# A change to a kernel

A Trainium2 kernel in Tile for eight cores. Each change is traced through the code before it is run; then its result is given, and at the end why.

## The inputs

From the reference program:

~~~python
D_MODEL = 2048
BATCH = 1
SEQ = 256
DEPTH = 2
CHUNK = 64
N_MIXERS = 2
D_FF = 4 * D_MODEL
NORM_EPS = 1e-6
HGRN_EXPAND = 128
HGRN_HEADS = D_MODEL // HGRN_EXPAND
HGRN_DF = HGRN_HEADS * HGRN_EXPAND
HGRN_DV = D_MODEL // HGRN_HEADS
GLA_HEADS = 4
GLA_KEY_DIM = D_MODEL // 2
GLA_VALUE_DIM = D_MODEL
GLA_DK = GLA_KEY_DIM // GLA_HEADS
GLA_DV = GLA_VALUE_DIM // GLA_HEADS
GLA_GATE_RANK = 16
GLA_GATE_NORMALIZER = 16.0
N_HGRN_LAYERS = (DEPTH + 1) // 2
N_GLA_LAYERS = DEPTH // 2
kernel_name = "hybrid_hgrn2_gla_sqrelu_sandwich"
_drawn_inputs = setup_float32
def setup_float32(seed: int = 0) -> dict:
    key = jax.random.key(0)
    ks = jax.random.split(key, 20)
    nrm = lambda k, shape, s: jax.random.normal(k, shape, jnp.float32) * s
    gain = lambda k, shape: 1.0 + 0.02 * jax.random.normal(k, shape, jnp.float32)
    hgrn_in = 3 * HGRN_DF + D_MODEL
    gla_in = 2 * GLA_KEY_DIM + 2 * GLA_VALUE_DIM + GLA_GATE_RANK
    return {
        "x": jax.random.normal(ks[0], (BATCH, SEQ, D_MODEL), jnp.float32),
        "norm_mix_pre": gain(ks[1], (DEPTH, D_MODEL)),
        "norm_mix_post": gain(ks[2], (DEPTH, D_MODEL)),
        "norm_mlp_pre": gain(ks[3], (DEPTH, D_MODEL)),
        "norm_mlp_post": gain(ks[4], (DEPTH, D_MODEL)),
        "hgrn_w_in": nrm(ks[5], (N_HGRN_LAYERS, D_MODEL, hgrn_in), D_MODEL ** -0.5),
        "hgrn_lb_logits": nrm(ks[6], (DEPTH + 1, HGRN_DF), 0.1),
        "hgrn_norm": gain(ks[7], (N_HGRN_LAYERS, HGRN_DV)),
        "hgrn_w_out": nrm(ks[8], (N_HGRN_LAYERS, D_MODEL, D_MODEL), D_MODEL ** -0.5),
        "gla_w_in": nrm(ks[9], (N_GLA_LAYERS, D_MODEL, gla_in), D_MODEL ** -0.5),
        "gla_w_gk": nrm(ks[10], (N_GLA_LAYERS, GLA_GATE_RANK, GLA_KEY_DIM), GLA_GATE_RANK ** -0.5),
        "gla_b_gk": nrm(ks[11], (N_GLA_LAYERS, GLA_KEY_DIM), 0.1),
        "gla_norm": gain(ks[12], (N_GLA_LAYERS, GLA_DV)),
        "gla_w_out": nrm(ks[13], (N_GLA_LAYERS, D_MODEL, D_MODEL), D_MODEL ** -0.5),
        "mlp_w_up": nrm(ks[14], (DEPTH, D_MODEL, D_FF), D_MODEL ** -0.5),
        "mlp_w_down": nrm(ks[15], (DEPTH, D_FF, D_MODEL), D_FF ** -0.5),
    }
def setup_float32(seed=0):
    import zlib
    import numpy as np
    out = dict(_drawn_inputs(seed))
    spreads = {}
    factors = {'norm_mlp_pre': 2.724,
     'norm_mlp_post': 3.076,
     'hgrn_lb_logits': 6.56,
     'gla_norm': 44.984,
     'norm_mix_post': 2.803,
     'hgrn_norm': 2.83,
     'gla_b_gk': 3.546}
    for name, (base, spread) in spreads.items():
        noise = np.random.default_rng([zlib.crc32(name.encode()), seed]).standard_normal(out[name].shape)
        drawn = base * np.exp(spread * noise) if base else spread * noise
        out[name] = __import__('jax').numpy.asarray(drawn.astype(out[name].dtype))
    for name, factor in factors.items():
        out[name] = (out[name] * factor).astype(out[name].dtype)
    return out
def setup_inputs():
    return {k: jnp.asarray(v).astype(jnp.bfloat16) for k, v in setup_float32(0).items()}
~~~

## The kernel

This version passes the check below. Parts that the changes do not touch are left out, as marked.

~~~python
import math
import numpy as np
import ml_dtypes
import concourse.bass as bass
import concourse.tile as tile
from concourse.masks import make_identity
from concourse import mybir
ALL = ("core_a", "core_b", "hbm")
F32 = mybir.dt.float32
BF16 = mybir.dt.bfloat16
A = mybir.AluOpType
ACT = mybir.ActivationFunctionType
ET = mybir.EngineType
D = 2048
KT = 16
# ... lines 16 to 18 left out
LEVELS = [1, 2, 4, 8, 16, 32, 64]
CLIP = -40.0
# ... lines 21 to 34 left out
    for li, s in enumerate(LEVELS):
# ... lines 36 to 42 left out
def kernel(tc, ins, outs):
# ... lines 44 to 50 left out
    with es:
        P = es.enter_context(tc.sbuf_pool(name="persist", bufs=1))
        W = es.enter_context(tc.tile_pool(name="wts", bufs=1))
        T = es.enter_context(tc.tile_pool(name="tmp", bufs=2))
        PS = es.enter_context(tc.psum_pool(name="psum", bufs=1))
        es.enter_context(tc.manual_schedule(engines={ET.PE, ET.SP}))
        def mm_bank(name="mm"):
            return PS.tile([128, 512], F32, name=name, tag="mm", bufs=4)
        def att_bank(name="att"):
            return PS.tile([128, 512], F32, name=name, tag="att", bufs=3)
        def st_bank(name="st"):
            return PS.tile([128, 512], F32, name=name, tag="st", bufs=1)
        x = ins["x"]
        xin = []
        for hf in range(2):
# ... lines 66 to 68 left out
        identb = P.tile([128, 128], BF16, name="identb")
        make_identity(nc, identb[:])
        nw = P.tile([128, 128], BF16, name="nw")
        for n, key in enumerate(("norm_mix_pre", "norm_mix_post", "norm_mlp_pre", "norm_mlp_post")):
            eng = nc.sync if n == 0 else nc.gpsimd
            eng.dma_start(out=nw[n * 32:(n + 1) * 32, :], in_=ins[key][:, :].rearrange("l (k p) -> (l k) p", p=128))
        misc = P.tile([128, 128], BF16, name="misc")
        nc.vector.memset(misc[:], 0.0)
        nc.gpsimd.dma_start(out=misc[0:6, :], in_=ins["hgrn_lb_logits"][:, :].rearrange("l (h p) -> (l h) p", p=128))
        nc.gpsimd.dma_start(out=misc[6:7, :], in_=ins["hgrn_norm"][:, :])
        nc.gpsimd.dma_start(out=misc[7:9, :], in_=ins["gla_norm"][:, :].rearrange("o (h p) -> (o h) p", p=128))
        nc.gpsimd.dma_start(out=misc[9:11, :], in_=ins["gla_b_gk"][:, :].rearrange("o (h p) -> (o h) p", p=128))
        masks_d = nc.inline_tensor(_masks(), name="lvl_masks")
        masks = P.tile([128, 448], BF16, name="masks")
        nc.gpsimd.dma_start(out=masks[:], in_=masks_d[:])
        xo = W.tile([32, D], BF16, name="xo", tag="up_2")
        for hf in range(2):
            nc.gpsimd.dma_start(out=xo[hf * 16:(hf + 1) * 16, :], in_=x[0, bass.ds(pid_pool * 16 + hf * 128, 16), :])
        wgk = P.tile([128, 256], BF16, name="wgk")
# ... lines 88 to 100 stand in the diff
            step = KT // npieces
            for i in range(npieces):
                src = ap[:, i * step:(i + 1) * step, off if off is not None else bass.ds(base_cols, ncols)]
                if L is None:
                    nc.sync.dma_start(out=t[:, i * step:(i + 1) * step, :], in_=src)
                else:
                    L.add(t[:, i * step:(i + 1) * step, :], src)
            return t
        def after(insts, dep):
            if dep is None:
                return
            info = mybir.DependencyInfo(mybir.DependencyClass.Sync, mybir.DependencyReason.DATA)
            for i in insts:
                tc.add_manual_dep(i.ins, dep.ins.name, info, reason="dma turn")
        wi = ins["hgrn_w_in"]
        w1 = {}
        for key, base in (("f", 2048), ("q", 0), ("v", 4096), ("g", 6144)):
            w1[key] = col_w(wi, pid_sp * 256 + base, 4 if key == "f" else 2, f"w1{key}", f"in_{key}")
        class Loads:
            def __init__(self):
                self.q = []
            def add(self, dst, src):
                self.q.append((dst, src))
            def go(self, n, dep=None):
                for dst, src in self.q[:n]:
                    after([nc.sync.dma_start(out=dst, in_=src)], dep)
                self.q = self.q[n:]
# ... lines 128 to 140 left out
        def load_down(L, l):
            tiles = []
            ap = ins["mlp_w_down"][l, :, :].rearrange("(k p) f -> p k f", p=128)
            for j in range(4):
                t = W.tile([128, 8, 512], BF16, name=f"dn{l}_{j}", tag=f"dn_{j}")
                for h in range(2):
                    L.add(t[:, 4 * h:4 * h + 4, :], ap[:, 4 * h:4 * h + 4, j * 512:(j + 1) * 512])
                tiles.append(t)
            return tiles
        WN = P.tile([128, 128], F32, name="WN")
        MS = P.tile([128, 16], F32, name="MS")
        Hs = [P.tile([128, KT, 16], F32, name=f"H{hf}") for hf in range(2)]
        def wn(n, l):
            return WN[:, n * 32 + l * 16:n * 32 + (l + 1) * 16]
# ... lines 155 to 161 stand in the diff
            nc.tensor.transpose(pt[:, 128:256], misc[:], identb[:])
            nc.vector.tensor_copy(WN[:], pt[:, 0:128])
            nc.vector.tensor_copy(MS[:], pt[:, 128:144])
            lg = MS[:, 0:6].rearrange("p (l h) -> p h l", h=2)
            nc.vector.tensor_reduce(mx[:], lg, axis=mybir.AxisListType.X, op=A.max)
            nc.vector.tensor_tensor(le[:], lg, mx[:].unsqueeze(2).broadcast_to([128, 2, 3]), op=A.subtract)
            nc.scalar.activation(le[:], le[:], ACT.Exp)
            nc.vector.tensor_reduce(lsum[:], le[:], axis=mybir.AxisListType.X, op=A.add)
            nc.vector.reciprocal(lsum[:], lsum[:])
            nc.vector.tensor_tensor(lb[:], le[:, :, 0], lsum[:], op=A.mult)
            nc.vector.tensor_scalar(oml[:], lb[:], -1.0, 1.0, op0=A.mult, op1=A.add)
            for l in range(2):
                nc.gpsimd.tensor_tensor(WW[:, l * 16:(l + 1) * 16], wn(1, l), wn(2, l), op=A.mult)
        WW = P.tile([128, 32], F32, name="WW")
        lb = P.tile([128, 2], F32, name="lb")
        oml = P.tile([128, 2], F32, name="oml")
        mx = P.tile([128, 2], F32, name="mx")
        le = P.tile([128, 2, 3], F32, name="le")
        lsum = P.tile([128, 2], F32, name="lsum")
        def power(o, i, scale, p):
            l = T.tile([128, 256], F32, name="rsl", tag="rsl")
            n = 1
            for d in i.shape[1:]:
                n *= d
            lv = l[:, 0:n]
# ... lines 187 to 207 stand in the diff
            hn = P.tile([128, KP, 128], BF16, name=f"hn0_{hf}")
            for g in range(4):
                pb = PS.tile([128, 4, 128], BF16, name="ptx", tag="mm", bufs=4)
# ... lines 211 to 217 stand in the diff
                        kt = g * 4 + k
                        nc.scalar.activation(hn[:, kt, :], pb[:, k, :], ACT.Copy, scale=WA[:, kt:kt + 1])
            hn0.append(hn)
        def own_rows():
            pxo = PS.tile([128, KT, 32], BF16, name="pxo", tag="st", bufs=1)
            for kt in range(KT):
                nc.tensor.transpose(pxo[:, kt, :], xo[:, kt * 128:(kt + 1) * 128], identb[0:32, 0:32])
            for hf in range(2):
                nc.scalar.activation(Hs[hf][:], pxo[:, :, hf * 16:(hf + 1) * 16], ACT.Copy)
# ... lines 227 to 233 stand in the diff
        def all_to_all(hf, send, n=KT):
            dst, src = RECV[hf][:, :, 0:n, :], send[:, :, 0:n, :]
            with tc.collective(replica_groups=GROUPS, shared_outs=[RECV[hf][:]], sems=1, stream=f"a2a{hf}") as cc:
                inc = cc.remote_dma_broadcast_einops(
                    dst.rearrange("p r k t -> p r (k t)"), src.rearrange("p r k t -> p r (k t)"),
                    remote_sem=cc.sems[0], rearrange="R p S f -> S p R f")
                cc.wait_inc(cc.sems[0], inc, acquire=[RECV[hf][:]])
        def all_gather(hf, mine, n=KT):
            with tc.collective(replica_groups=GROUPS, shared_outs=[HN[hf][:]], sems=1, stream=f"ag{hf}") as cc:
                inc = cc.remote_dma_broadcast_einops(
# ... lines 244 to 255 stand in the diff
            pb = pb or mm_bank(name)
# ... lines 257 to 306 stand in the diff
            for u in range(nu):
                g = att_bank("g")
# ... lines 309 to 318 stand in the diff
                        nc.tensor.matmul(gd[:, 256 + u * 128:256 + (u + 1) * 128], lhsT=prev.X[:, d, :], rhs=at.X[:, d, :],
                                         start=(n == 0), stop=(n == len(dts) - 1), skip_group_check=True)
                mg = T.tile([128, 448], BF16, name="mg", tag="mg")
                nc.vector.tensor_tensor(mg[:], g[:, 0:448], masks[:], op=A.mult)
                at.MG.append(mg)
            md = T.tile([128, nu, 128], BF16, name="md", tag="md")
            nc.vector.tensor_tensor(md[:], gd[:, 0:nu * 128].rearrange("p (u t) -> p u t", u=nu),
                                    ident[:].unsqueeze(1).broadcast_to([128, nu, 128]), op=A.mult)
            at.MD = md
            if hf == 1:
                mxx = T.tile([128, nu, 128], BF16, name="mxx", tag="mxx")
                nc.scalar.activation(mxx[:], gd[:, 256:256 + nu * 128].rearrange("p (u t) -> p u t", u=nu), ACT.Copy)
                at.MX = mxx
        def attn_out(hf, at, prev, nu):
            ob = mm_bank("oT")
            for e in range(2):
# ... lines 335 to 337 left out
                nc.tensor.matmul(o, lhsT=vs, rhs=at.MD[:, u, :], start=True, stop=False, skip_group_check=True)
                for li, s in enumerate(LEVELS):
                    oo = o.rearrange("p (n e s) -> p n e s", e=2, s=s)[:, :, 1, :]
                    last = hf == 0 and li == 6
                    nc.tensor.matmul(oo, lhsT=vs, rhs=at.MG[u][:, li * 64:(li + 1) * 64].rearrange("p (n s) -> p n s", s=s), start=False, stop=last, skip_group_check=True)
                if hf == 1:
                    nc.tensor.matmul(o, lhsT=prev.v[:, e * 128:(e + 1) * 128], rhs=at.MX[:, u, :], start=False, stop=True, skip_group_check=True)
            return ob
        def evac_v(pb, scale=1.0):
            v = T.tile([128, 256], BF16, name="v", tag="v", bufs=2)
# ... lines 348 to 364 stand in the diff
            for b in range(4):
                pb = mm_bank("po")
                for m in range(4):
                    for k in range(2):
                        mt = b * 4 + m
                        nc.tensor.matmul(pb[:, m * 128:(m + 1) * 128], lhsT=wt[:, k, mt * 128:(mt + 1) * 128], rhs=on[:, k, :],
                                         start=(k == 0), stop=(k == 1), skip_group_check=True)
                last = evac_send(send, pb, b)
            return last
        def col_sums(m):
            sq = T.tile([128, KT, 16], F32, name="sq", tag="sq", bufs=1)
            nc.scalar.activation(sq[:], m, ACT.Square)
# ... lines 377 to 379 left out
        def all_sums(part):
            sb = st_bank("sb")
            nc.tensor.matmul(sb[:, 0:16], lhsT=ones[:], rhs=part[:], start=True, stop=True)
            return sb[:, 0:16]
        def bt(ap):
            return ap.unsqueeze(1).broadcast_to([128, KT, 16])
        def bk(ap):
            return ap.unsqueeze(2).broadcast_to([128, KT, 16])
        def mtile(hf):
            return T.tile([128, KT, 16], F32, name="m", tag=f"m{hf}", bufs=1)
# ... lines 390 to 393 left out
        def reduce_dve(hf):
# ... lines 395 to 397 left out
        def reduce_pe(hf):
            pm = att_bank("pm")
            for r in range(8):
                nc.tensor.matmul(pm[:, 0:256], lhsT=identb[:], rhs=RECV[hf][:, r, 0:KT, :].rearrange("p k t -> p (k t)"),
                                 start=(r == 0), stop=(r == 7), skip_group_check=True)
            return pm[:, 0:256].rearrange("p (k t) -> p k t", t=16)
        def reduce_gla(hf):
            ps = [att_bank("pa"), att_bank("pa")]
            sb = st_bank("sh")
            nc.tensor.matmul(sb[:, 0:128], lhsT=onesb[:], rhs=RECV[hf][:, :, KT, :], start=True, stop=True)
            for h in range(4):
                for r in range(2):
                    nc.tensor.matmul(ps[h // 2][:, (h % 2) * 256:(h % 2 + 1) * 256], lhsT=identb[:],
                                     rhs=RECV[hf][:, 2 * h + r, 0:KT, :].rearrange("p k t -> p (k t)"),
                                     start=(r == 0), stop=(r == 1), skip_group_check=True)
            hs = T.tile([128, 4, 16], F32, name="hs", tag="hs")
# ... lines 414 to 426 stand in the diff
            with tc.high_priority():
                m = red(hf)
                hwa = wtile(hf, "hwa")
                nc.gpsimd.tensor_tensor(hwa[:], Hs[hf][:], bk(wn(2, l)), op=A.mult)
                part = col_sums(m)
                mww = wtile(hf, "mww")
                nc.vector.tensor_tensor(mww[:], m, bk(WW[:, l * 16:(l + 1) * 16]), op=A.mult)
            yield
            with tc.high_priority():
                sb = all_sums(part)
                rs = t16("rs")
                rsqrt(rs[:], sb, 1.0 / D)
                nc.vector.tensor_tensor(mww[:], mww[:], bt(rs[:]), op=A.mult)
                hw = T.tile([128, KP, 16], BF16, name="hw", tag=f"hw{hf}", bufs=1)
                hwi[hf] = nc.vector.tensor_tensor(hw[:, 0:KT, :], mww[:], hwa[:], op=A.add)
# ... lines 442 to 449 stand in the diff
            lv = t16("lv")
            nc.scalar.activation(lv[:], sb, ACT.Ln, bias=epst[:], scale=1.0 / D)
            c1, c2 = T.tile([128, 16], F32, name="c1", tag=f"c1{hf}", bufs=1), T.tile([128, 16], F32, name="c2", tag=f"c2{hf}", bufs=1)
            nc.scalar.activation(c1[:], lv[:], ACT.Exp, scale=-1.0)
            nc.scalar.activation(c2[:], lv[:], ACT.Exp, scale=-2.0)
            rs2[hf] = (c1, c2)
            yield
        def chain_mlp(hf, l, red, tail):
            c1, c2 = rs2[hf]
            with tc.high_priority():
                m = red(hf)
                part = col_sums(m)
                mw = wtile(hf, "mw")
                nc.vector.tensor_tensor(mw[:], m, bk(wn(3, l)), op=A.mult)
                mc = wtile(hf, "mc")
                nc.gpsimd.tensor_tensor(mc[:], mw[:], bt(c1[:]), op=A.mult)
            yield
            with tc.high_priority():
                sb = all_sums(part)
                var = t16("var")
                nc.vector.tensor_tensor(var[:], sb, c2[:], op=A.mult)
                rs = t16("rs")
                rsqrt(rs[:], var[:], 1.0 / D)
                nc.vector.tensor_tensor(mc[:], mc[:], bt(rs[:]), op=A.mult)
                tail(hf, mc)
            yield
        def tail_mix(hf, mc):
# ... lines 477 to 482 left out
        def mlp_up(hf, up, hooks={}):
            u = T.tile([128, 8, 128], BF16, name="u", tag=f"u{hf}", bufs=1)
            for b in range(2):
                pb = mm_bank("pu")
                for m in range(4):
                    mt = b * 4 + m
                    for k in range(KT):
                        nc.tensor.matmul(pb[:, m * 128:(m + 1) * 128], lhsT=up[k // 4][:, k % 4, mt * 128:(mt + 1) * 128], rhs=HN[hf][:, :, k, :],
                                         start=(k == 0), stop=(k == KT - 1), skip_group_check=True)
                    if mt in hooks:
                        next(hooks[mt])
                r = T.tile([128, 512], F32, name="r", tag="r", bufs=1)
                nc.scalar.activation(r[:], pb[:], ACT.Relu)
                nc.scalar.activation(u[:, b * 4:b * 4 + 4, :].rearrange("p m t -> p (m t)"), r[:], ACT.Square)
            return u
        def mlp_down(hf, dn, u, hooks={}):
            send = send_tile(hf)
            for b in range(4):
                pb = mm_bank("pd")
                for m in range(4):
                    for k in range(8):
                        nc.tensor.matmul(pb[:, m * 128:(m + 1) * 128], lhsT=dn[b][:, k, m * 128:(m + 1) * 128], rhs=u[:, k, :],
                                         start=(k == 0), stop=(k == 7), skip_group_check=True)
                last = evac_send(send, pb, b)
                if b in hooks:
                    next(hooks[b])
            all_to_all(hf, send)
            return last
        def rhs0(hf):
            return lambda k: hn0[hf][:, k, :]
        def rhsn(hf):
            return lambda k: HN[hf][:, :, k, :]
        HC = hn0
        def rhsc(hf):
# ... lines 517 to 545 stand in the diff
            at[hf].gs = gate(proj_T(w1["g"], rhs0(hf), 0, 256, "pg"), hg_gain)
        def hg_out_a(hf):
            a = at[hf]
            a.ob = attn_out(hf, a, at[0], 2)
            a.osq = T.tile([128, 256], BF16, name="osq", tag="osq")
            nc.scalar.activation(a.osq[:], a.ob[:, 0:256], ACT.Square)
            a.t = T.tile([128, 256], F32, name="ot", tag="ot", bufs=1)
            nc.vector.tensor_tensor(a.t[:], a.ob[:, 0:256], a.gs[:].rearrange("p h t -> p (h t)"), op=A.mult)
        def hg_out_b(hf):
            a = at[hf]
            sb = mm_bank("osum")
            nc.tensor.matmul(sb[:, 0:256], lhsT=onesb[:], rhs=a.osq[:], start=True, stop=True)
            rs = T.tile([128, 256], F32, name="ors", tag="ors", bufs=1)
            rsqrt(rs[:], sb[:, 0:256], 1.0 / 128)
            a.on = T.tile([128, 2, 128], BF16, name="on", tag="on")
            nc.vector.tensor_tensor(a.on[:].rearrange("p h t -> p (h t)"), a.t[:], rs[:], op=A.mult)
        def hg_out_c(hf):
            send = send_tile(hf)
# ... lines 564 to 579 stand in the diff
        next(cA)
        hg_out_b(1)
        next(cA)
        L0.go(4, hg_out_c(1))
        next(cA)
        cB = chain_mix(1, 0, reduce_dve)
        wg = ins["gla_w_in"]
        w2 = {}
        L1 = Loads()
        w2["r"] = col_w(wg, None, 1, "w2r", "in_r", ncols=16, off=slice(6144, 6160), L=L1)
        for key, base, mul, slot in (("k", 1024, None, "in_f"), ("q", 0, None, "in_q"), ("v", 2048, 256, "in_v"), ("g", 4096, 256, "in_g")):
            off = (pid_sp // 2) * 256 + base if mul is None else pid_sp * 256 + base
            w2[key] = col_w(wg, off, 2, f"w2{key}", slot, L=L1)
        w2r = w2["r"]
        wout2 = load_out(L1, ins["gla_w_out"], "wout2")
        u = [None, None]
        u[0] = mlp_up(0, up1, {0: cB, 5: cB})
        L0.go(4, hwi[1])
        L1.go(4, hwi[1])
        L1.go(3, mlp_down(0, dn1, u[0], {0: cB}))
        cA = chain_mlp(0, 0, reduce_dve, tail_mix)
        u[1] = mlp_up(1, up1, {0: cA, 6: cA})
# ... lines 602 to 611 stand in the diff
            nc.gpsimd.memset(rpad[hf][:], 0.0)
# ... lines 613 to 653 stand in the diff
            at[hf].gs = gate(proj_T(w2["g"], rhsn(hf), 0, 256, "pg"), gl_gain, at[hf].rsb)
        def gl_attn(hf):
            a = at[hf]
            a.send = send_tile(hf)
            ob = attn_out(hf, a, at[0], 1)
            a.on = T.tile([128, 2, 128], BF16, name="on", tag="on")
            nc.vector.tensor_tensor(a.on[:].rearrange("p h t -> p (h t)"), ob[:, 0:256], a.gs[:].rearrange("p h t -> p (h t)"), op=A.mult)
            osq = T.tile([128, 256], F32, name="osq", tag="ot", bufs=1)
            nc.scalar.activation(osq[:], ob[:, 0:256], ACT.Square)
            nc.gpsimd.tensor_tensor(a.send[:, :, KT, :], osq[:, 0:128].rearrange("p (s t) -> p s t", t=16),
                                    osq[:, 128:256].rearrange("p (s t) -> p s t", t=16), op=A.add)
        def gl_out(hf):
# ... lines 666 to 704 stand in the diff
        mlp_down(1, dn2, u[1])
        cB = chain_mlp(1, 1, reduce_pe, tail_out)
        next(cB); next(cB)
~~~

## The check

Each version is built for the chip and then run in the instruction-level simulator with its race detector on. The run must end, and the outputs must be finite and agree with the reference within bounds. A version can fail by a data race, a semaphore race, a deadlock, NaN or inf, wrong values, a read of memory that it has not written, or a refusal by the build. The simulator fills memory that was never written with NaN and refuses most reads of bytes that still belong to an earlier tile. Tile gives a tile its slot at its first write; tiles of one tag take their slots in the order in which the code first writes them, while other ready work may be reordered; a deadlock over slots is found when the kernel is built.

## Change 1, to the kernel above

~~~diff
--- before.py
+++ after.py
@@ -88,13 +88,15 @@
         nc.vector.memset(wgk[:], 0.0)
         nc.gpsimd.dma_start(out=wgk[0:16, :], in_=ins["gla_w_gk"][0, :, :])
         ident = P.tile([128, 128], F32, name="ident")
-        nc.vector.tensor_copy(ident[:], identb[:])
+        nc.gpsimd.tensor_copy(ident[:], identb[:])
         ones = P.tile([128, 128], F32, name="ones")
         nc.vector.memset(ones[:], 1.0)
         onesb = P.tile([128, 128], BF16, name="onesb")
         nc.vector.memset(onesb[:], 1.0)
         epst = P.tile([128, 1], F32, name="epst")
         nc.vector.memset(epst[:], EPS)
+        c40 = P.tile([128, 1], F32, name="c40")
+        nc.vector.memset(c40[:], -CLIP)
         def col_w(wt, base_cols, npieces, name, slot, ncols=256, off=None, L=None):
             ap = wt[0, :, :].rearrange("(k p) f -> p k f", p=128)
             t = W.tile([128, KT, ncols], BF16, name=name, tag=slot)
@@ -155,7 +157,8 @@
         ptm = PS.tile([128, 1024], BF16, name="ptm", tag="st", bufs=1)
         nc.tensor.transpose(ptm[:, 0:32], nw[0:32, :], identb[0:32, 0:32])
         WA = P.tile([128, 32], F32, name="WA")
-        nc.vector.tensor_copy(WA[:], ptm[:, 0:32])
+        with tc.high_priority():
+            nc.vector.tensor_copy(WA[:], ptm[:, 0:32])
         def late_consts():
             pt = PS.tile([128, 1024], BF16, name="ptc", tag="st", bufs=1)
             nc.tensor.transpose(pt[:, 0:128], nw[:], identb[:])
@@ -187,21 +190,24 @@
             if len(i.shape) == 3:
                 lv = lv.rearrange("p (a b) -> p a b", b=i.shape[2])
             nc.scalar.activation(lv, i, ACT.Ln, bias=epst[:], scale=scale)
-            nc.scalar.activation(o, lv, ACT.Exp, scale=p)
+            return nc.scalar.activation(o, lv, ACT.Exp, scale=p)
         def rsqrt(o, i, scale):
-            power(o, i, scale, -0.5)
+            return power(o, i, scale, -0.5)
         hn0 = []
         for hf in range(2):
             xt = xin[hf]
             ss = T.tile([128, 2], F32, name=f"xss{hf}")
             jk = W.tile([128, 2048], F32, name=f"xjunk{hf}", tag="dn_2")
             junk, junk2 = jk[:, 0:1024], jk[:, 1024:2048]
-            nc.scalar.activation(junk, xt[:, 0:1024], ACT.Square, accum_out=ss[:, 0:1])
+            sqi = nc.scalar.activation(junk, xt[:, 0:1024], ACT.Square, accum_out=ss[:, 0:1])
+            if hf == 1:
+                info = mybir.DependencyInfo(mybir.DependencyClass.NoSync, mybir.DependencyReason.DATA)
+                tc.add_manual_dep(sqi.ins, last_rs.ins.name, info, reason="first half first")
             nc.vector.scalar_tensor_tensor(junk2, xt[:, 1024:2048], 1.0, xt[:, 1024:2048], op0=A.mult, op1=A.mult, accum_out=ss[:, 1:2])
             s1 = T.tile([128, 1], F32, name=f"xs1{hf}")
             nc.vector.tensor_tensor(s1[:], ss[:, 0:1], ss[:, 1:2], op=A.add)
             rs = T.tile([128, 1], F32, name=f"xrs{hf}")
-            rsqrt(rs[:], s1[:], 1.0 / D)
+            last_rs = rsqrt(rs[:], s1[:], 1.0 / D)
             xs = W.tile([128, D], BF16, name=f"xs{hf}", tag=["dn_3", "up_3"][hf])
             for g in range(2):
                 nc.vector.tensor_scalar(xs[:, g * 1024:(g + 1) * 1024], xt[:, g * 1024:(g + 1) * 1024], rs[:], None, op0=A.mult)
@@ -211,7 +217,7 @@
                 for k in range(4):
                     kt = g * 4 + k
                     nc.tensor.transpose(pb[:, k, :], xs[:, kt * 128:(kt + 1) * 128], identb[:])
-                if g % 2 == 0:
+                if g != 1:
                     nc.vector.tensor_tensor(hn[:, g * 4:g * 4 + 4, :], pb[:], WA[:, g * 4:g * 4 + 4].unsqueeze(2).broadcast_to([128, 4, 128]), op=A.mult)
                 else:
                     for k in range(4):
@@ -227,7 +233,7 @@
         L0 = Loads()
         wout1 = load_out(L0, ins["hgrn_w_out"], "wout1")
         up1 = load_up(L0, 0)
-        L0.go(5)
+        L0.go(7)
         dn1 = load_down(L0, 0)
         HN = [P.tile([128, 8, KP, 16], BF16, name=f"HN{hf}") for hf in range(2)]
         RECV = [P.tile([128, 8, KP, 16], BF16, name=f"RECV{hf}") for hf in range(2)]
@@ -244,12 +250,12 @@
                     HN[hf][:, :, 0:n, :].rearrange("p r k t -> p r (k t)"), mine[:, 0:n, :].rearrange("p k t -> p (k t)"),
                     remote_sem=cc.sems[0], repeat="R p f -> S p R f")
                 cc.wait_inc(cc.sems[0], inc, acquire=[HN[hf][:]])
-        def proj_T(wt, rhs, c0, ncols, name):
-            pb = mm_bank(name)
+        def proj_T(wt, rhs, c0, ncols, name, pb=None, p0=0):
+            pb = pb or mm_bank(name)
             nm = ncols // 128
             for m in range(nm):
                 for k in range(KT):
-                    nc.tensor.matmul(pb[:, m * 128:(m + 1) * 128], lhsT=wt[:, k, c0 + m * 128:c0 + (m + 1) * 128], rhs=rhs(k),
+                    nc.tensor.matmul(pb[:, p0 + m * 128:p0 + (m + 1) * 128], lhsT=wt[:, k, c0 + m * 128:c0 + (m + 1) * 128], rhs=rhs(k),
                                      start=(k == 0), stop=(k == KT - 1), skip_group_check=True)
             return pb
         def proj_tok(wt, rhs, ncols, name, pb=None, c0=0):
@@ -257,50 +263,37 @@
             for k in range(KT):
                 nc.tensor.matmul(pb[:, c0:c0 + ncols], lhsT=rhs(k), rhs=wt[:, k, 0:ncols], start=(k == 0), stop=(k == KT - 1), skip_group_check=True)
             return pb
-        KL = [P.tile([128, 2, 7, 128], BF16, name=f"KL{hf}") for hf in range(2)]
-        def sig_from(pb, rsb=None):
-            xc = T.tile([128, 256], F32, name="xc", tag="xc", bufs=3)
-            if rsb is not None:
-                nc.vector.tensor_tensor(xc[:].rearrange("p (e t) -> p e t", t=128), pb[:, 0:256].rearrange("p (e t) -> p e t", t=128),
-                                        rsb.unsqueeze(1).broadcast_to([128, 2, 128]), op=A.mult)
-                nc.vector.tensor_scalar(xc[:], xc[:], CLIP, None, op0=A.max)
-            else:
-                nc.vector.tensor_scalar(xc[:], pb[:, 0:256], CLIP, None, op0=A.max)
+        KQL = [P.tile([128, 7, 2, 128], BF16, name=f"KQL{hf}") for hf in range(2)]
+        def sig_from(x):
+            r = T.tile([128, 256], F32, name="xc", tag="xc", bufs=3)
+            nc.scalar.activation(r[:], x, ACT.Relu, bias=c40[:])
             e = T.tile([128, 256], F32, name="se", tag="se")
-            nc.scalar.activation(e[:], xc[:], ACT.Exp, scale=-1.0)
+            nc.scalar.activation(e[:], r[:], ACT.Exp, scale=-1.0, bias=c40[:])
             nc.scalar.activation(e[:], e[:], ACT.Ln, bias=1.0)
             s = T.tile([128, 256], F32, name="sg", tag="sg", bufs=2)
             nc.scalar.activation(s[:], e[:], ACT.Exp, scale=-1.0)
-            return xc, s
+            return r, s
         def blk(ap, s, which):
             return ap.rearrange("p h (n e s) -> p h n e s", e=2, s=s)[:, :, :, which, :]
-        def decay_levels(hf, q, k, f, at):
-            at.q0 = T.tile([128, 2, 128], BF16, name="q0", tag="q0")
-            nc.vector.tensor_copy(at.q0[:], q[:])
-            at.KL = KL[hf]
-            nc.vector.tensor_copy(at.KL[:, :, 0, :], k[:])
-            at.QL = T.tile([128, 2, 7, 64], BF16, name="QL", tag="QL")
-            pre = T.tile([128, 2, 128], F32, name="pre", tag="pre", bufs=1)
-            nc.vector.tensor_copy(pre[:], f[:])
-            suf = T.tile([128, 2, 128], F32, name="suf", tag="suf", bufs=1)
-            nc.vector.memset(suf[:], 1.0)
+        def new_kq(a):
+            a.KQ = T.tile([128, 2, 2, 128], F32, name="kq", tag="kq")
+            a.SP = T.tile([128, 2, 2, 128], F32, name="sp", tag="sp")
+            nc.gpsimd.memset(a.SP[:, 0], 1.0)
+        def pat(ap, off, dims):
+            return bass.AP(ap.tensor, ap.offset + off, [list(ap.ap[0])] + dims)
+        def decay_levels(hf, at):
+            kq, sp = at.KQ[:], at.SP[:]
+            at.KL = KQL[hf]
+            at.KQb = T.tile([128, 2, 2, 128], BF16, name="kqb", tag="kqb")
+            nc.scalar.activation(at.KQb[:], kq, ACT.Copy)
             for li, s in enumerate(LEVELS):
-                nb = 64 // s
-                qo = at.QL[:, :, li, :].rearrange("p h (n s) -> p h n s", s=s)
-                pv, sv = pre[:], suf[:]
-                nc.vector.tensor_tensor(qo, blk(q[:], s, 1), blk(pv, s, 1), op=A.mult)
-                if s > 1:
-                    nc.vector.tensor_tensor(at.KL[:, :, li, :], k[:], sv, op=A.mult)
-                last = pre[:].rearrange("p h (n e s) -> p h n e s", e=2, s=s)
-                to = last[:, :, :, 1, s - 1:s].broadcast_to([128, 2, nb, s])
-                te = last[:, :, :, 0, s - 1:s].broadcast_to([128, 2, nb, s])
-                nc.vector.tensor_tensor(blk(sv, s, 0), blk(sv, s, 0), to, op=A.mult)
-                nc.vector.tensor_tensor(blk(pv, s, 1), blk(pv, s, 1), te, op=A.mult)
+                nb = 128 // s
+                two = [[256 + s, 2], [2 * s, nb], [1, s]]
+                nc.vector.tensor_tensor(pat(at.KL[:, li], 0, [[s, 2], [2 * s, nb], [1, s]]), pat(kq, 0, two), pat(sp, 0, two), op=A.mult)
+                tot = [[-s, 2], [2 * s, nb], [0, s]]
+                nc.vector.tensor_tensor(pat(sp, 0, two), pat(sp, 0, two), pat(sp, 256 + 2 * s - 1, tot), op=A.mult)
             at.X = T.tile([128, 2, 128], BF16, name="xlev", tag=f"xlev{hf}", bufs=1)
-            if hf == 0:
-                nc.vector.tensor_tensor(at.X[:], k[:], suf[:], op=A.mult)
-            else:
-                nc.vector.tensor_tensor(at.X[:], q[:], pre[:], op=A.mult)
+            nc.vector.tensor_tensor(at.X[:], at.KQ[:, hf], at.SP[:, hf], op=A.mult)
         def scores(hf, at, prev, nu):
             at.MG, at.MD, at.MX = [], [], []
             gd = att_bank("gd")
@@ -309,10 +302,12 @@
                 dts = [u] if nu == 2 else [0, 1]
                 for li in range(7):
                     for n, d in enumerate(dts):
-                        nc.tensor.matmul(g[:, li * 64:(li + 1) * 64], lhsT=at.KL[:, d, li, :], rhs=at.QL[:, d, li, :],
+                        s = LEVELS[li]
+                        kl = at.KL[:, li, d, :] if li else at.KQb[:, 0, d, :]
+                        nc.tensor.matmul(g[:, li * 64:(li + 1) * 64], lhsT=kl, rhs=at.KL[:, li, d, :].rearrange("p (n e s) -> p n e s", e=2, s=s)[:, :, 1, :],
                                          start=(n == 0), stop=(n == len(dts) - 1), skip_group_check=True)
                 for n, d in enumerate(dts):
-                    nc.tensor.matmul(gd[:, u * 128:(u + 1) * 128], lhsT=at.KL[:, d, 0, :], rhs=at.q0[:, d, :],
+                    nc.tensor.matmul(gd[:, u * 128:(u + 1) * 128], lhsT=at.KQb[:, 0, d, :], rhs=at.KQb[:, 1, d, :],
                                      start=(n == 0), stop=(n == len(dts) - 1), skip_group_check=True)
                 if hf == 1:
                     for n, d in enumerate(dts):
@@ -348,17 +343,23 @@
             nc.scalar.activation(v[:], pb[:, 0:256], ACT.Copy, scale=scale)
             return v
         def gate(pb, gains, rsb=None):
-            xc, s = sig_from(pb, rsb)
+            x = pb[:, 0:256]
+            if rsb is not None:
+                xg = T.tile([128, 2, 128], F32, name="xg", tag="xg")
+                nc.vector.tensor_tensor(xg[:], x.rearrange("p (e t) -> p e t", t=128), rsb.unsqueeze(1).broadcast_to([128, 2, 128]), op=A.mult)
+                x = xg[:].rearrange("p e t -> p (e t)")
+            r, s = sig_from(x)
             gs = T.tile([128, 2, 128], F32, name="gs", tag="gs")
+            nc.vector.scalar_tensor_tensor(gs[:].rearrange("p e t -> p (e t)"), r[:], -CLIP, s[:], op0=A.subtract, op1=A.mult)
             for e in range(2):
-                nc.vector.scalar_tensor_tensor(gs[:, e, :], xc[:, e * 128:(e + 1) * 128], gains[e], s[:, e * 128:(e + 1) * 128], op0=A.mult, op1=A.mult)
+                nc.gpsimd.tensor_scalar(gs[:, e, :], gs[:, e, :], gains[e], None, op0=A.mult)
             return gs
         def send_tile(hf):
             return T.tile([128, 8, KP, 16], BF16, name="send", tag=f"send{hf}", bufs=1)
-        def evac_send(send, pb, b):
+        def evac_send(send, pb, b, act=False):
             dst = send[:, :, b * 4:b * 4 + 4, :].rearrange("p s m t -> p m s t")
             src = pb[:].rearrange("p (m s t) -> p m s t", m=4, t=16)
-            if b % 2 == 0:
+            if b % 2 == 0 and not act:
                 return nc.vector.tensor_copy(dst, src)
             return nc.scalar.activation(dst, src, ACT.Copy)
         def out_proj(send, wt, on):
@@ -414,13 +415,14 @@
             nc.vector.tensor_reduce(hs[:], sb[:, 0:128].rearrange("p (h r t) -> p h t r", r=2, t=16), axis=mybir.AxisListType.X, op=A.add)
             rsh = T.tile([128, 4, 16], F32, name="rsh", tag="rsh")
             rsqrt(rsh[:], hs[:], 1.0 / 512)
-            mh = T.tile([128, 4, KT, 16], F32, name="mh", tag="mh", bufs=1)
+            mh = T.tile([128, 4, KT, 16], BF16, name="mh", tag="mh", bufs=1)
             for i in range(2):
                 nc.vector.tensor_tensor(mh[:, 2 * i:2 * i + 2, :, :], ps[i][:].rearrange("p (h k t) -> p h k t", h=2, t=16),
                                         rsh[:, 2 * i:2 * i + 2, :].unsqueeze(2).broadcast_to([128, 2, KT, 16]), op=A.mult)
-            m = mtile(hf)
-            nc.vector.tensor_reduce(m[:], mh[:].rearrange("p h k t -> p k t h"), axis=mybir.AxisListType.X, op=A.add)
-            return m[:]
+            pm = att_bank("pm")
+            for h in range(4):
+                nc.tensor.matmul(pm[:, 0:256], lhsT=identb[:], rhs=mh[:, h].rearrange("p k t -> p (k t)"), start=(h == 0), stop=(h == 3), skip_group_check=True)
+            return pm[:, 0:256].rearrange("p (k t) -> p k t", t=16)
         rs2 = [None, None]
         hwi = [None, None]
         def chain_mix(hf, l, red):
@@ -442,8 +444,8 @@
                 all_gather(hf, hw)
             mw = wtile(hf, "mw")
             nc.vector.tensor_tensor(mw[:], m, bk(wn(1, l)), op=A.mult)
-            nc.gpsimd.tensor_tensor(mw[:], mw[:], bt(rs[:]), op=A.mult)
-            nc.gpsimd.tensor_tensor(Hs[hf][:], Hs[hf][:], mw[:], op=A.add)
+            nc.vector.tensor_tensor(mw[:], mw[:], bt(rs[:]), op=A.mult)
+            nc.vector.tensor_tensor(Hs[hf][:], Hs[hf][:], mw[:], op=A.add)
             part = col_sums(Hs[hf][:])
             yield
             sb = all_sums(part)
@@ -517,29 +519,24 @@
             return lambda k: HC[hf][:, k, :]
         at = [K(), K()]
         hg_gain = [MS[:, 6:7], MS[:, 6:7]]
-        def hg_f():
-            pbs = [mm_bank("pf"), mm_bank("pf")]
+        def proj2(wt, hf, name):
+            pb = mm_bank(name)
             for k in range(KT):
                 for m in range(2):
-                    for hf in range(2):
-                        nc.tensor.matmul(pbs[hf][:, m * 128:(m + 1) * 128], lhsT=w1["f"][:, k, m * 128:(m + 1) * 128], rhs=rhs0(hf)(k),
-                                         start=(k == 0 and m == 0), stop=(k == KT - 1), skip_group_check=True)
-            late_consts()
-            for hf in range(2):
-                _, s = sig_from(pbs[hf])
-                f = T.tile([128, 2, 128], F32, name="fg", tag="fg")
-                for h in range(2):
-                    nc.vector.tensor_scalar(f[:, h, :], s[:, h * 128:(h + 1) * 128], oml[:, h:h + 1], lb[:, h:h + 1], op0=A.mult, op1=A.add)
-                k = T.tile([128, 2, 128], F32, name="kk", tag="kk")
-                nc.vector.tensor_scalar(k[:], f[:], -1.0, 1.0, op0=A.mult, op1=A.add)
-                at[hf].f, at[hf].k = f, k
+                    nc.tensor.matmul(pb[:, m * 128:(m + 1) * 128], lhsT=wt[:, k, m * 128:(m + 1) * 128], rhs=rhs0(hf)(k),
+                                     start=(k == 0 and m == 0), stop=(k == KT - 1), skip_group_check=True)
+            return pb
+        def hg_f(hf):
+            new_kq(at[hf])
+            _, s = sig_from(proj2(w1["f"], hf, "pf")[:, 0:256])
+            f, k = at[hf].SP[:, 1], at[hf].KQ[:, 0]
+            for h in range(2):
+                nc.vector.tensor_scalar(f[:, h, :], s[:, h * 128:(h + 1) * 128], oml[:, h:h + 1], lb[:, h:h + 1], op0=A.mult, op1=A.add)
+            nc.vector.tensor_scalar(k, f, -1.0, 1.0, op0=A.mult, op1=A.add)
         def hg_q(hf):
-            pb = proj_T(w1["q"], rhs0(hf), 0, 256, "pq")
-            xc, s = sig_from(pb)
-            q = T.tile([128, 2, 128], F32, name="qq", tag="qq")
-            nc.vector.tensor_tensor(q[:].rearrange("p h t -> p (h t)"), xc[:], s[:], op=A.mult)
-            at[hf].q = q
-            decay_levels(hf, q, at[hf].k, at[hf].f, at[hf])
+            r, s = sig_from(proj2(w1["q"], hf, "pq")[:, 0:256])
+            nc.vector.scalar_tensor_tensor(at[hf].KQ[:, 1].rearrange("p h t -> p (h t)"), r[:], -CLIP, s[:], op0=A.subtract, op1=A.mult)
+            decay_levels(hf, at[hf])
         def hg_v(hf):
             at[hf].v = evac_v(proj_tok(w1["v"], rhs0(hf), 256, "pv"))
         def hg_g(hf):
@@ -564,16 +561,19 @@
             last = out_proj(send, wout1, at[hf].on)
             all_to_all(hf, send)
             return last
-        hg_f()
-        hg_q(0); hg_q(1)
+        late_consts()
+        hg_f(0)
+        hg_f(1)
+        hg_q(0)
+        hg_q(1)
         own_rows()
         hg_v(0); hg_g(0)
+        hg_v(1)
         scores(0, at[0], at[0], 2)
-        hg_v(1)
+        hg_g(1)
         hg_out_a(0)
-        hg_g(1)
         hg_out_b(0)
-        L0.go(4, hg_out_c(0))
+        L0.go(2, hg_out_c(0))
         cA = chain_mix(0, 0, reduce_pe)
         scores(1, at[1], at[0], 2)
         hg_out_a(1)
@@ -602,10 +602,6 @@
         L1.go(3, hwi[0])
         L2 = Loads()
         up2 = load_up(L2, 1)
-        L2.go(4, mlp_down(1, dn1, u[1]))
-        dn2 = load_down(L2, 1)
-        cB = chain_mlp(1, 0, reduce_dve, tail_mix)
-        next(cB)
         gl_gain = [MS[:, 7:8], MS[:, 8:9]]
         rpad = [P.tile([128, 128], BF16, name=f"rpad{hf}") for hf in range(2)]
         for hf in range(2):
@@ -613,41 +609,44 @@
         at = [K(), K()]
         def gl_k(hf):
             a = at[hf]
-            nc.vector.tensor_copy(HC[hf][:].rearrange("p k (r t) -> p k r t", t=16), HN[hf][:].rearrange("p r k t -> p k r t"))
+            new_kq(a)
             sb = st_bank("sx")
             nc.tensor.matmul(sb[:, 0:128], lhsT=onesb[:], rhs=HN[hf][:, :, KT, :], start=True, stop=True, skip_group_check=True)
+            pk = proj_T(w2["k"], rhsn(hf), 0, 256, "pk")
+            nc.scalar.activation(HC[hf][:].rearrange("p k (r t) -> p k r t", t=16), HN[hf][:].rearrange("p r k t -> p k r t"), ACT.Copy)
+            a.rsx = T.tile([128, 129], F32, name="rsx", tag="rsx")
+            rsqrt(a.rsx[:, 0:128], sb[:, 0:128], 1.0 / D)
+            a.rsb, a.rsc = a.rsx[:, 0:128], a.rsx[:, 128:129]
+            nc.vector.tensor_tensor(a.KQ[:, 0], pk[:, 0:256].rearrange("p (h t) -> p h t", t=128), a.rsb.unsqueeze(1).broadcast_to([128, 2, 128]), op=A.mult)
+        def gl_r(hf):
+            a = at[hf]
+            sb = st_bank("sy")
             nc.tensor.matmul(sb[:, 128:129], lhsT=HC[hf][:, KT, :], rhs=onesb[:, 0:1], start=True, stop=True, skip_group_check=True)
-            rsx = T.tile([128, 129], F32, name="rsx", tag="rsx")
-            rsqrt(rsx[:], sb[:, 0:129], 1.0 / D)
-            a.rsb, a.rsc = rsx[:, 0:128], rsx[:, 128:129]
+            rsqrt(a.rsc, sb[:, 128:129], 1.0 / D)
             pb = proj_tok(w2r, rhsc(hf), 16, "pr")
             nc.vector.tensor_scalar(rpad[hf][:, 0:16], pb[:, 0:16], a.rsc, None, op0=A.mult)
-            pk = proj_T(w2["k"], rhsn(hf), 0, 256, "pk")
-            a.k = T.tile([128, 2, 128], F32, name="kk", tag="kk")
-            nc.vector.tensor_tensor(a.k[:], pk[:, 0:256].rearrange("p (h t) -> p h t", t=128), a.rsb.unsqueeze(1).broadcast_to([128, 2, 128]), op=A.mult)
+        def gl_q(hf):
+            a = at[hf]
+            pq = proj_T(w2["q"], rhsn(hf), 0, 128, "pq")
             ptr = PS.tile([128, 128], BF16, name="ptr", tag="att", bufs=3)
             nc.tensor.transpose(ptr[:], rpad[hf][:], identb[:])
             rT = T.tile([128, 128], BF16, name="rT", tag="rT")
             nc.vector.tensor_copy(rT[:], ptr[:])
+            proj_T(w2["q"], rhsn(hf), 128, 128, "pq", pq, 128)
             pg = att_bank("pgk")
             for d in range(2):
                 nc.tensor.matmul(pg[:, d * 128:(d + 1) * 128], lhsT=wgk[:, d * 128:(d + 1) * 128], rhs=rT[:], start=True, stop=True, skip_group_check=True)
-            xg = T.tile([128, 2, 128], F32, name="xg", tag="xc", bufs=3)
+            xg = T.tile([128, 2, 128], F32, name="xg", tag="xg")
             for d in range(2):
-                nc.vector.tensor_scalar(xg[:, d, :], pg[:, d * 128:(d + 1) * 128], MS[:, 9 + d:10 + d], None, op0=A.add)
+                nc.scalar.activation(xg[:, d, :], pg[:, d * 128:(d + 1) * 128], ACT.Identity, bias=MS[:, 9 + d:10 + d])
             ab = T.tile([128, 2, 128], F32, name="ab", tag="se")
             nc.scalar.activation(ab[:], xg[:], ACT.Abs)
             nc.scalar.activation(ab[:], ab[:], ACT.Exp, scale=-1.0)
             nc.scalar.activation(ab[:], ab[:], ACT.Ln, bias=1.0)
             nc.vector.scalar_tensor_tensor(xg[:], xg[:], 0.0, ab[:], op0=A.min, op1=A.subtract)
-            a.f = T.tile([128, 2, 128], F32, name="fg", tag="fg")
-            nc.scalar.activation(a.f[:], xg[:], ACT.Exp, scale=1.0 / 16)
-        def gl_q(hf):
-            a = at[hf]
-            pq = proj_T(w2["q"], rhsn(hf), 0, 256, "pq")
-            a.q = T.tile([128, 2, 128], F32, name="qq", tag="qq")
-            nc.vector.scalar_tensor_tensor(a.q[:], pq[:, 0:256].rearrange("p (h t) -> p h t", t=128), 1.0 / 16, a.rsb.unsqueeze(1).broadcast_to([128, 2, 128]), op0=A.mult, op1=A.mult)
-            decay_levels(hf, a.q, a.k, a.f, a)
+            nc.scalar.activation(a.SP[:, 1], xg[:], ACT.Exp, scale=1.0 / 16)
+            nc.vector.scalar_tensor_tensor(a.KQ[:, 1], pq[:, 0:256].rearrange("p (h t) -> p h t", t=128), 1.0 / 16, a.rsb.unsqueeze(1).broadcast_to([128, 2, 128]), op0=A.mult, op1=A.mult)
+            decay_levels(hf, a)
         def gl_v(hf):
             at[hf].v = evac_v(proj_tok(w2["v"], rhsc(hf), 256, "pv"), at[hf].rsc)
         def gl_g(hf):
@@ -666,39 +665,45 @@
             last = out_proj(at[hf].send, wout2, at[hf].on)
             all_to_all(hf, at[hf].send, KP)
             return last
-        gl_k(0); gl_q(0); gl_v(0)
+        def early():
+            gl_k(0); gl_r(0); gl_q(0)
+            yield
+        L2.go(4, mlp_down(1, dn1, u[1], {1: early()}))
+        dn2 = load_down(L2, 1)
+        cB = chain_mlp(1, 0, reduce_pe, tail_mix)
+        gl_v(0)
+        gl_g(0)
         next(cB)
         L2.go(4, hwi[1])
-        gl_g(0)
         scores(0, at[0], at[0], 1)
         gl_attn(0)
         L2.go(4, gl_out(0))
         cA = chain_mix(0, 1, reduce_gla)
-        gl_k(1); gl_q(1); gl_v(1)
+        gl_k(1); gl_r(1); gl_q(1); gl_v(1)
         next(cA)
         gl_g(1)
         next(cA)
         L2.go(4, hwi[0])
+        next(cA)
         scores(1, at[1], at[0], 1)
-        next(cA)
         gl_attn(1)
         gl_out(1)
         cB = chain_mix(1, 1, reduce_gla)
         u[0] = mlp_up(0, up2, {5: cB})
         mlp_down(0, dn2, u[0], {0: cB, 2: cB})
-        ov = out[0, :, :].flatten().rearrange("(x q p) -> q x p", q=128, p=128)
+        ov = out[0, :, :].flatten().rearrange("(x q p) -> q x p", q=128, p=256)
         def tail_out(hf, mc):
-            hT = T.tile([128, 16, KT], BF16, name="hT", tag="hT", bufs=1)
-            nc.vector.tensor_tensor(hT[:].rearrange("p t k -> p k t"), Hs[hf][:], mc[:], op=A.add)
+            hT = T.tile([128, 2, 16, 8], BF16, name="hT", tag="hT", bufs=1)
+            nc.vector.tensor_tensor(hT[:].rearrange("p g t j -> p t j g"), Hs[hf][:].rearrange("p (j g) t -> p t j g", g=2), mc[:].rearrange("p (j g) t -> p t j g", g=2), op=A.add)
             pf = PS.tile([128, 256], BF16, name="pfin", tag="att", bufs=3)
             for g in range(2):
-                nc.tensor.transpose(pf[:, g * 128:(g + 1) * 128], hT[:, g * 8:(g + 1) * 8, :].rearrange("p t k -> p (t k)"), identb[:])
+                nc.tensor.transpose(pf[:, g * 128:(g + 1) * 128], hT[:, g].rearrange("p t j -> p (t j)"), identb[:])
             fin = T.tile([128, 2, 128], BF16, name="fin", tag="fin", bufs=1)
             nc.vector.tensor_copy(fin[:].rearrange("p g q -> p (g q)"), pf[:])
             with tc.collective(replica_groups=GROUPS, shared_outs=[OUTB[hf][:]], sems=1, stream=f"fin{hf}") as cc:
                 inc = cc.remote_dma_broadcast_einops(OUTB[hf][:], fin[:].rearrange("p g q -> p (g q)"), remote_sem=cc.sems[0], repeat="R p f -> S p R f")
                 cc.wait_inc(cc.sems[0], inc, acquire=[OUTB[hf][:]])
-            nc.sync.dma_start(out=ov[:, hf * 16:(hf + 1) * 16, :], in_=OUTB[hf][:].rearrange("p r (g q) -> p (r g) q", g=2))
+            nc.sync.dma_start(out=ov[:, hf * 8:(hf + 1) * 8, :], in_=OUTB[hf][:])
         OUTB = [W.tile([128, 8, 256], BF16, name=f"outb{hf}", tag=f"in_{'fq'[hf]}") for hf in range(2)]
         cA = chain_mlp(0, 1, reduce_dve, tail_out)
         u[1] = mlp_up(1, up2, {0: cA, 6: cA})
~~~

### Trace

1. Hunks in order.
- `ident` copied by gpsimd; new `c40` [128,1] = 40.
- `WA` copy gets priority.
- `power`/`rsqrt` return an instruction; `sqi` gets a NoSync edge after `last_rs`.
- hn0 evacuation: group 3 moves to DVE.
- `L0.go(5)` becomes 7, and a later 4 becomes 2.
- `proj_T` gets `pb`, `p0`.
- `KQL`, `sig_from`, `new_kq`, `pat`, `decay_levels`: tags kq, sp, kqb, and hand-built patterns.
- `scores` operands; `gate`; an unused `act` argument.
- `reduce_gla`: bf16 `mh`, and a PE sum in a third att bank.
- `chain_mix`: two gpsimd ops move to DVE.
- `proj2`, `hg_f`, `hg_q`; new order of the HGRN calls.
- Layer-1 calls: `cB` moved, `gl_k` split into `gl_k`/`gl_r`, `early()` hooked into `mlp_down(1)`.
- `tail_out`: `p=256` layout.

2. `c40` and `sig_from`. `r = relu(x + 40)`, so `r - 40 = max(x, -40)`. `Exp` with scale -1 and bias 40 gives exp(-(r-40)), at most e^40, finite. `gate` uses `r[:], -CLIP, s[:], op0=A.subtract`, which is (r-40)*s. `c40` is memset before any call. The gpsimd `tensor_scalar` works in place on `gs` in SBUF, with gains in `MS`, also SBUF, so the Trainium skill's bar on GpSimd touching PSUM is not met here. Closes.

3. `sqi` edge. For hf=0 no edge is added, and `last_rs` is then set by `rsqrt`. For hf=1 a Square waits behind the first half's Exp, both on ACT, and that Exp does not depend on the second half. No cycle.

4. `L0.go(7)`. New split 7+2+4+4 = 17, old 5+4+4+4 = 17. The extra early loads may wait for `xo` (tag up_2). Its readers are the `own_rows` transposes on PE, which need the w1 pieces queued on SP earlier and the gpsimd-loaded `xo`, and nothing later on SP. Closes.

5. `decay_levels`, s=1: nb=128, `two = [[257,2],[2,128],[1,1]]`. e=0 addresses k and suf at even positions, e=1 q and pre at 256+1+2n. The output takes 2n and 2n+1, 256 elements. s=8: nb=16, steps 264, 16, 1; output 8, 16, 1. s=64: nb=2, block starts 0 and 128, which are the two heads. All stay inside 512.
`tot` starts at 256+2s-1: e=0 reads the pre total of the odd block, e=1, after -s, that of the even block. Does the in-place update destroy an operand? The odd totals are read in the e=0 half and written only in the e=1 half; the even totals are never written. It is an fp32 tensor_tensor, which the Trainium skill gives no 2-port mode, so the stream is in ascending order. Three free dims per pattern match the three-3-D layout that the skill names. Closes.

6. `scores`. `KL[:, li, d, :]` as lhsT now carries q*pre in the odd key rows. These rows give finite products that `mg` multiplies by `masks`. `_masks` is mostly left out. A level's score pairs an even key block with the odd query block of the same pair, so odd key rows have to be masked already, because the old code filled them too with k*suf. The rhs takes the e=1 blocks, 64 columns in (n s) order as `QL` had. Closes.

7. `proj2`: `start=(k == 0 and m == 0)`. The first matmul clears the bank's bits, and the m=1 group finds its bits clear and overwrites. That is the idiom the Trainium skill allows for two groups with disjoint columns in one bank. In `gl_q`, the second `proj_T` starts in columns 128:256 after the first 128 are complete: bits are cleared, data kept. Closes.

8. `late_consts()` now runs before `hg_f(0)`, so `lb` and `oml` are written before `tensor_scalar(f[:, h, :] ...)`. `new_kq` writes SP[:,0] and `hg_f` SP[:,1] and KQ[:,0]; `hg_q` writes KQ[:,1]. All four quarters are written before `decay_levels`.

9. Banks. `reduce_gla` uses `pa`, `pa`, `pm`: three att slots. `pm` is held until `mw` in the second part of `chain_mix`; between those two nexts stand only `gl_g(1)` (mm), or in the last case mlp matmuls (mm). The third `next(cA)` now precedes `scores(1)`. No slot cycle. `tail_out`: x = 16, slice of 8, OUTB [128,8,256]; feature j*256+g*128+p matches kt = 2j+g. Closes.

10. The generators. `chain_mlp` is printed whole: part one ends at its first `yield` after `mc`; part two does `all_sums`, the scaling, and `tail(hf, mc)`. Two nexts are therefore needed. Counts:
- `chain_mlp(0, 0, ...)`: hooks {0: cA, 6: cA}, two.
- final `cB = chain_mlp(1, 1, ...)`: two.
- `chain_mlp(1, 0, ...)` before the change: `next(cB)` straight after its creation, and a second after `gl_v(0)`. Two.
- after the change: the first `next(cB)` is among the removed lines. The new text runs `cB = chain_mlp(1, 0, reduce_pe, tail_mix)`, `gl_v(0)`, `gl_g(0)`, `next(cB)`, `L2.go(4, hwi[1])`, `scores(0, ...)`. One.
Does another line advance it? `early()` yields only its own body, and the mlp_down hook is `{1: early()}`. The name is next bound by `cB = chain_mix(1, 1, reduce_gla)`. So `tail_mix(1, mc)` never runs.

11. Consequence. `tail_mix`'s body is left out, but it is the only step between the layer-0 MLP and `gl_k(1)` that can refresh `HN[1]` and add the MLP result to `Hs[1]`. `gl_k(1)` reads `rhs=HN[hf][:, :, KT, :]`. Who wrote column KT of `HN[1]`? `chain_mix(1, 0, ...)` calls `all_gather(hf, hw)` with `n=KT`, so its destination is `HN[hf][:, :, 0:n, :]`, columns 0 to KT-1. `HN` is a persistent tile with no memset in the lines around its creation. The printed lines show no writer of column KT for half 1. `acquire=[HN[hf][:]]` names the whole tile, so the dependency bookkeeping does not expose the gap.

12. The simulator fills such bytes with NaN. The onesb matmul puts NaN in `sb[:, 0:128]`, `rsqrt(a.rsx[:, 0:128], ...)` carries it to `a.rsb`, then KQ, the scores and the second half's output. The bytes belong to no earlier tile of a rotated slot, so the refusal for stale bytes does not apply.

13. Does the missing all-gather cause a hang or a race first? All eight cores skip it alike, so no wait is left without its sender. RECV[1] is read by `reduce_pe(1)` before `gl_out(0)` in PE order. Peers reach `gl_out(1)` only behind `reduce_gla(0)`, which needs this core's `gl_out(0)` data. Matmuls complete in program order, so that read is ordered. `mc` and `part` simply go unread.

14. Ranking: the dropped second `next(cB)` is certain on every schedule. The first effect is a NaN from column KT of `HN[1]` in `gl_k(1)`. If that column were initialised in an unseen line, wrong values would follow, since half 1 would lack the layer-0 MLP. A report worded as an unwritten read is the other possibility. The forecast is a failure by NaN.

Verdict before the run: it produces NaN or inf (chance of passing: 3 in 100).

### Result

The version read memory that it had not written, or went out of bounds.

~~~text
concourse.bass_interp.WorkerFailure: Worker process crashed during simulation: 2 (exit code 1), 7 (exit code 1), 8 (exit code 1)
Worker 2 raised RuntimeError: Attempt to read data for sbuf tensor HN1_278 (id: 58) accessed memory that's partially uninitialized
(The other workers' errors are in this exception's `raised`, and on stderr.)
~~~

## Trying a fix

Steps 10 and 11 found the fault: one `next(cB)` drives the two-part `chain_mlp(1, 0, ...)`, so `tail_mix(1, mc)` never runs. Worker 2's `HN1_278` is `HN[1]`, likely unwritten in column `KT`. The missing advance goes between `gl_v(0)` and `gl_g(0)`, keeping PE projections around `reduce_pe`.

~~~diff
--- before.py
+++ after.py
@@ -673,4 +673,5 @@
         cB = chain_mlp(1, 0, reduce_pe, tail_mix)
         gl_v(0)
+        next(cB)
         gl_g(0)
         next(cB)
~~~

Two advances run both parts, so the tail can refresh HN[1] before gl_k(1). The other generators have their counts: three for each chain_mix, two for each chain_mlp. The reduce takes one att bank, whose readers stand before scores(0), and all_sums finds the st bank free. The remaining risk lies in what the first failure hid: rounding of the bf16 mh, the layer-1 reductions and the new output layout. These trace cleanly, so a pass is likely. Chance of passing: 85 in 100.

The patched version passed the check.

The pass confirms the missing advance: with both parts run, `HN[1]` is fully written before it is read, and the outputs agree. It also bears out what the try called likely, a guess at the left-out `tail_mix`. The patch cures the fault, adds no other order and gives up no part of the change; it was not run on a chip. The place between `gl_v(0)` and `gl_g(0)` was not tested against others.

## Why change 1 failed

The deciding rule comes from the code: a generator's later part runs only when it is advanced, and `tail(hf, mc)` stands in the second part of `chain_mlp`. Before change 1 the first `next(cB)` stood straight after the generator's creation and the second after `gl_v(0)`.

A chip would be harmed too (not run): half 1 would go on without the layer-0 MLP tail.

The trace in hindsight. The trace had the cause right, but its forecast of the manner, NaN, was not: the simulator refused the read. Steps 10 and 11 decided it; the count of one advance where two are needed recounts correctly.

Step 12 is false in "The onesb matmul puts NaN in `sb[:, 0:128]`": the run stopped at a read of partially uninitialized memory, before any NaN result was reported. Step 14 repeats it in "The first effect is a NaN", though it lists an unwritten read as a possibility.

The failing run settles the doubt whether an unseen line initialises the bytes that were read: none does. Step 11 rested on the left-out body of `tail_mix`, step 6 on the left-out `_masks`; the pass of the patched version bears out both. No second fault was hidden behind the first.

To carry over. When a change moves the creation of a generator that emits kernel stages, or moves or removes its `next` calls, count its `next` calls against its `yield`s before the name is rebound, and check who still writes each column that later code reads.
